# A change to a kernel

A Trainium2 kernel in Tile for eight cores. Each change is traced through the code before it is run; then its result is given, and at the end why.

## The inputs

From the reference program:

~~~python
D_MODEL = 1024
BATCH = 1
SEQ = 512
DEPTH = 2
CHUNK = 64
N_MIXERS = 2
EPS = 1e-6
A_HEADS = 16
A_HEAD_DIM = 64
A_KV_HEADS = 2
A_GROUP = A_HEADS // A_KV_HEADS
A_WINDOW = 128
A_WINDOW_CHUNKS = A_WINDOW // CHUNK
ROPE_THETA = 500000.0
ROPE_DIM = A_HEAD_DIM // 4
A_Q_COLS = A_HEADS * A_HEAD_DIM
A_KV_COLS = A_KV_HEADS * A_HEAD_DIM
A_IN_COLS = A_Q_COLS + 2 * A_KV_COLS
R_HEADS = 4
R_QK_DIM = D_MODEL // R_HEADS
R_V_DIM = 2 * D_MODEL // R_HEADS
R_ROT_BASE = 10000.0
R_QK_COLS = R_HEADS * R_QK_DIM
R_V_COLS = R_HEADS * R_V_DIM
R_IN_COLS = 2 * R_QK_COLS + 2 * R_V_COLS
D_FF = 2816
CONV_WIDTH = 3
N_A_LAYERS = (DEPTH + 1) // 2
N_B_LAYERS = DEPTH // 2
kernel_name = "hybrid_swa_sink_retention_convffn"
_drawn_inputs = setup_float32
def setup_float32(seed: int = 0) -> dict:
    key = jax.random.key(0)
    ks = jax.random.split(key, 14)
    f32 = jnp.float32
    def w(k, shape, fan_in):
        return jax.random.normal(k, shape, f32) * (fan_in ** -0.5)
    return {
        "x": jax.random.normal(ks[0], (BATCH, SEQ, D_MODEL), f32),
        "norm1_g": 1.0 + 0.02 * jax.random.normal(ks[1], (DEPTH, D_MODEL), f32),
        "norm2_g": 1.0 + 0.02 * jax.random.normal(ks[2], (DEPTH, D_MODEL), f32),
        "attn_w_qkv": w(ks[3], (N_A_LAYERS, D_MODEL, A_IN_COLS), D_MODEL),
        "attn_w_o": w(ks[4], (N_A_LAYERS, A_Q_COLS, D_MODEL), A_Q_COLS),
        "attn_q_gain": 1.0 + 0.02 * jax.random.normal(ks[5], (N_A_LAYERS, A_HEAD_DIM), f32),
        "attn_k_gain": 1.0 + 0.02 * jax.random.normal(ks[6], (N_A_LAYERS, A_HEAD_DIM), f32),
        "attn_sinks": 0.5 * jax.random.normal(ks[7], (N_A_LAYERS, A_HEADS), f32),
        "ret_w_in": w(ks[8], (N_B_LAYERS, D_MODEL, R_IN_COLS), D_MODEL),
        "ret_w_o": w(ks[9], (N_B_LAYERS, R_V_COLS, D_MODEL), R_V_COLS),
        "ffn_w_up": w(ks[10], (DEPTH, D_MODEL, 2 * D_FF), D_MODEL),
        "ffn_conv_w": w(ks[11], (DEPTH, CONV_WIDTH, 1, 2 * D_FF), CONV_WIDTH),
        "ffn_conv_b": 0.01 * jax.random.normal(ks[12], (DEPTH, 2 * D_FF), f32),
        "ffn_w_down": w(ks[13], (DEPTH, D_FF, D_MODEL), D_FF),
    }
def setup_float32(seed=0):
    import zlib
    import numpy as np
    out = dict(_drawn_inputs(seed))
    spreads = {}
    factors = {'attn_q_gain': 8.0,
     'attn_k_gain': 8.0,
     'attn_sinks': 8.0,
     'ffn_conv_b': 4.667,
     'norm2_g': 2.923}
    for name, (base, spread) in spreads.items():
        noise = np.random.default_rng([zlib.crc32(name.encode()), seed]).standard_normal(out[name].shape)
        drawn = base * np.exp(spread * noise) if base else spread * noise
        out[name] = __import__('jax').numpy.asarray(drawn.astype(out[name].dtype))
    for name, factor in factors.items():
        out[name] = (out[name] * factor).astype(out[name].dtype)
    return out
def setup_inputs():
    return {k: jnp.asarray(v).astype(jnp.bfloat16) for k, v in setup_float32(0).items()}
~~~

## The kernel

This version passes the check below. Parts that the changes do not touch are left out, as marked.

~~~python
import math
import numpy as np
import concourse.bass as bass
from concourse import mybir
BF = mybir.dt.bfloat16
F32 = mybir.dt.float32
F16 = mybir.dt.float16
ALU = mybir.AluOpType
AF = mybir.ActivationFunctionType
AX = mybir.AxisListType
P = 128
T = 512
D = 1024
NH = 2
TH = T // NH
KT = D // P
EPS = 1e-6
C = 8
FF = 2816
FS = FF // C
MP = [128, 128, 96]
SL = [8, 8, 6]
ALL = ("core_a", "core_b", "hbm")
def input_shard_spec():
    return {
        "attn_w_o": (None, None, ALL),
        "ret_w_o": (None, None, ALL),
        "ffn_w_down": (None, None, ALL),
    }
def _host_tables():
    import ml_dtypes
    f = np.float32
    bf = ml_dtypes.bfloat16
    pos = np.arange(T, dtype=f)
    inv = np.power(f(500000.0), -np.arange(8, dtype=f) * f(2.0) / f(16.0)).astype(f)
    ang = pos[:, None] * inv[None, :]
    ca, sa = np.cos(ang).astype(f), np.sin(ang).astype(f)
    arot = np.concatenate([ca, ca, -sa, sa], axis=1)
    arot = arot.reshape(4, P, 32).transpose(1, 0, 2).reshape(P, 128)
    inv = np.power(f(10000.0), -np.arange(128, dtype=f) * f(2.0) / f(256.0)).astype(f)
    ang = inv[:, None] * pos[None, :]
    rc, rs = np.cos(ang), np.sin(ang)
    ident = np.eye(P, dtype=f)
    pairs = np.zeros((P, 4), f)
    for r in range(C):
        pairs[r, r // 2] = 1
    cb = np.concatenate([ident, np.ones((P, P), f), pairs], axis=1).astype(bf)
    rr = np.concatenate([rc, rs], axis=1).astype(bf)
    lg = np.log1p(-np.power(f(2.0), f(-5.0) - np.arange(4, dtype=f))).astype(f)
    s = np.arange(P)[:, None]
    t = np.arange(T)[None, :]
    ok = (s // 64) <= (t // 64)
    dec = np.where(ok[None], np.exp(lg[:, None, None] * np.abs(t - s)[None].astype(f)), 0.0) / 16.0
    return arot.astype(f), cb, rr, dec.astype(f)
def kernel(tc, ins, outs):
    nc = tc.nc
    out = outs[0]
    x = ins["x"]
    arot_np, cb_np, rr_np, dec_np = _host_tables()
    arot_d = nc.inline_tensor(arot_np, name="arot_tab")
    cb_d = nc.inline_tensor(cb_np, name="cb_tab")
    rr_d = nc.inline_tensor(rr_np, name="rr_tab")
    dec_d = nc.inline_tensor(dec_np, name="dec_tab")
    sp, ac = nc.sync, nc.scalar
    V, A, PE, G = nc.vector, nc.scalar, nc.tensor, nc.gpsimd
    pid_s = sp.partition_id()
    pid_a = ac.partition_id()
    from contextlib import ExitStack
    es = ExitStack()
    with es:
        ET = mybir.EngineType
        es.enter_context(tc.manual_schedule(engines={ET.PE, ET.DVE, ET.Activation, ET.Pool}))
        cp = es.enter_context(tc.sbuf_pool(name="cp", bufs=1))
        wk = es.enter_context(tc.sbuf_pool(name="wk", bufs=2))
        early_cm = tc.sbuf_pool(name="early", bufs=1)
        ea = early_cm.__enter__()
        pm = es.enter_context(tc.psum_pool(name="pm", bufs=5))
        pst = es.enter_context(tc.psum_pool(name="pst", bufs=2))
        pw = es.enter_context(tc.psum_pool(name="pw", bufs=1))
        def ct(name, shape, dt=BF, tag=None):
            return cp.tile(shape, dt, name=name, tag=tag or name)
        def et(name, shape, dt=BF, bufs=2):
            return ea.tile(shape, dt, name=name, tag=name, bufs=bufs)
        def mm(o, l, r, st, sp_):
            PE.matmul(o, l, r, start=st, stop=sp_)
        wz = ct("wz", [P, 512])
        V.memset(wz[:], 0.0)
        wps = pw.tile([P, 512], F32, name="warm")
        def warm(n, w=512):
            ps = wps
            for _ in range(n):
                mm(ps[:, 0:w], wz[:, 0:P], wz[:, 0:w], True, True)
        xt = [et(f"xt{i}", [P, D], bufs=1) for i in range(4)]
        wq = et("wq", [P, KT, 256], bufs=1)
        wo = ct("wo", [P, KT, P])
        cb = ct("cb", [P, 260])
        arot = ct("arot", [P, 4, 32], F32)
        rr = ct("rr", [P, 2, T])
        dec = ct("dec", [P, T], F32)
        xown = ct("xown", [P, 4, P])
        wup = [[ct(f"wup0{ab}", [P, KT, FS]) for ab in range(2)], None]
        wdn = [ct("wdn0", [P, 22, P]), None]
        wri = [ct(f"wri{n}", [P, KT, 256]) for n in range(4)]
        wro = ct("wro", [P, 16, P])
        grow = ct("grow", [11, P])
        crow = ct("crow", [16, FS])
        Gt = ct("Gt", [P, 2, 16])
        gcr = ct("gcr", [P, 2])
        gcol = ct("gcol", [P, 2], F32)
        grot = ct("grot", [P, 2, 32], F32)
        arg = ct("arg", [P, 4, 2, 32], F32)
        sk = ct("sk", [P, 2])
        ident = cb[:, 0:128]
        ones = cb[:, 128:256]
        pairs = cb[0:8, 256:260]
        sp.dma_start(out=cb[:], in_=cb_d[:, :])
        for i in range(2):
            sp.dma_start(out=xt[i][:], in_=x[0, i * P:(i + 1) * P, :])
        wqd = ins["attn_w_qkv"]
        kv_a = pid_a // 4
        ac.dma_start(out=wq[:, :, 0:128], in_=wqd[0, :, bass.ds(pid_a * 128, 128)].rearrange("(k p) c -> p k c", p=P))
        ac.dma_start(out=wq[:, :, 128:192], in_=wqd[0, :, bass.ds(kv_a * 64 + 1024, 64)].rearrange("(k p) c -> p k c", p=P))
        ac.dma_start(out=wq[:, :, 192:256], in_=wqd[0, :, bass.ds(kv_a * 64 + 1152, 64)].rearrange("(k p) c -> p k c", p=P))
        sp.dma_start(out=grow[0:8, :], in_=ins["norm1_g"][0, :].rearrange("(k c) -> k c", c=P))
        for i in range(2, 4):
            sp.dma_start(out=xt[i][:], in_=x[0, i * P:(i + 1) * P, :])
        for a, nm_ in enumerate(("attn_q_gain", "attn_k_gain")):
            sp.dma_start(out=Gt[:, a, :], in_=ins[nm_][0:1, 0:16].broadcast_to([P, 16]))
            for b in range(2):
                sp.dma_start(out=gcr[b * 64:b * 64 + 64, a:a + 1], in_=ins[nm_][0:1, :].rearrange("o c -> c o"))
        sp.dma_start(out=arot[:], in_=arot_d[:, :].rearrange("p (t c) -> p t c", c=32))
        sp.dma_start(out=sk[:], in_=ins["attn_sinks"][0:1, bass.ds(pid_s * 2, 2)].broadcast_to([P, 2]))
        sp.dma_start(out=wo[:], in_=ins["attn_w_o"][0].rearrange("(p k) c -> p k c", p=P))
        sp.dma_start(out=xown[:], in_=x[0, :, bass.ds(pid_s * 128, 128)].rearrange("(t p) c -> p t c", p=P))
        sp.dma_start(out=grow[8:9, :], in_=ins["norm2_g"][0:1, bass.ds(pid_s * 128, 128)])
        sp.dma_start(out=grow[9:10, :], in_=ins["norm1_g"][1:2, bass.ds(pid_s * 128, 128)])
        sp.dma_start(out=grow[10:11, :], in_=ins["norm2_g"][1:2, bass.ds(pid_s * 128, 128)])
        def load_up(l):
            for ab in range(2):
                sp.dma_start(out=wup[l][ab][:],
                             in_=ins["ffn_w_up"][l, :, bass.ds(pid_s * FS + ab * FF, FS)].rearrange("(k p) c -> p k c", p=P))
        def load_down(l):
            src = ins["ffn_w_down"][l].rearrange("(r q) c -> r q c", r=C)
            for j in range(3):
                sp.dma_start(out=wdn[l][:, 8 * j:8 * j + SL[j], :],
                             in_=src[:, j * P:j * P + MP[j], :].rearrange("r (p a) c -> r p a c", p=16))
        wrd = ins["ret_w_in"]
        hd_s = pid_s // 2
        def gate(dst, src):
            G.tensor_copy(dst, src)
        def load_ri(n, src=None):
            if src is not None:
                gate(wri[n][0:1, 0, 0:1], src)
            off = [hd_s * 256, hd_s * 256 + 1024, pid_s * 256 + 2048, pid_s * 256 + 4096][n]
            sp.dma_start(out=wri[n][:], in_=wrd[0, :, bass.ds(off, 256)].rearrange("(k p) c -> p k c", p=P))
        def load_rd(src):
            gate(rr[0:1, 0, 0:1], src)
            gate(dec[0:1, 0:1], src)
            sp.dma_start(out=rr[:], in_=rr_d[:, :].rearrange("p (a t) -> p a t", a=2))
            sp.dma_start(out=dec[:], in_=dec_d[bass.ds(hd_s, 1), :, :].rearrange("o p t -> (o p) t"))
        def load_ro(src):
            gate(wro[0:1, 0, 0:1], src)
            sp.dma_start(out=wro[:], in_=ins["ret_w_o"][0].rearrange("(k p) c -> p k c", p=P))
        load_up(0)
        load_ri(1)
        load_ri(0)
        for l in range(2):
            for ab in range(2):
                r0 = l * 8 + ab * 4
                sp.dma_start(out=crow[r0:r0 + 3, :], in_=ins["ffn_conv_w"][l, :, 0, bass.ds(pid_s * FS + ab * FF, FS)])
                sp.dma_start(out=crow[r0 + 3:r0 + 4, :], in_=ins["ffn_conv_b"][l:l + 1, bass.ds(pid_s * FS + ab * FF, FS)])
        load_down(0)
        warm(11)
        tg = pm.tile([P, 16], BF, name="mm")
        PE.transpose(tg[:, 0:8], grow[0:8, :], ident[0:8, 0:8])
        gc1 = ct("gc1", [P, 8], F32)
        V.tensor_copy(gc1[:], tg[:, 0:8])
        nsk = ct("nsk", [P, 2], F32)
        skf = ct("skf", [P, 2], F32)
# ... lines 180 to 183 left out
        V.memset(mexp[:, 1, :], -1.0)
        mexp8 = ct("mexp8", [P, 8], F32)
        V.memset(mexp8[:], -0.5)
        epsD = ct("epsD", [P, 2], F32)
        V.memset(epsD[:, 0:1], D * EPS)
        V.memset(epsD[:, 1:2], 512 * EPS)
        dgt = ct("dg", [P, 3, 3, P])
        dg = [dgt, dgt]
        wqs = et("wqs", [P, KT, 256], F16, bufs=1)
        id16 = ct("id16", [P, P], F16)
        go = ct("go", [P, NH, KT, TH])
        gx = [ct("gx0", [P, NH, C, TH]), ct("gx1", [P, NH, C, TH]), None]
        gst = [ct(f"gst{i}", [C, NH, TH]) for i in range(4)]
        gh = [ct("gh0", [P, NH, 22, TH], tag="gh"), None]
# ... lines 198 to 201 left out
        def open_cc(shared, n):
            nonlocal cc
            cm = tc.collective(replica_groups=groups, shared_outs=shared, sems=n)
            cc = cm.__enter__()
            sems[:] = list(cc.sems)
            return cm
        cm1 = open_cc([go[:], gx[0][:], gx[1][:], gst[0][:], gst[1][:], gh[0][:]], 16)
        def send(dst, src, pat, **kw):
            s = sems.pop(0)
            inc = cc.remote_dma_broadcast_einops(dst, src, remote_sem=s, repeat=pat, **kw)
            return s, inc, dst
        def recv(tok):
            s, inc, dst = tok
            cc.wait_inc(s, inc, acquire=[dst])
        xT = et("xT", [P, KT, T], bufs=1)
        qkT = et("qkT", [P, 2, T], F16, bufs=1)
        Vo = et("Vo", [P, 4, 64], bufs=1)
        Ve = et("Ve", [P, 5, 64], bufs=1)
        V.memset(Ve[:, 0, :], 0.0)
        x1 = ct("x1", [P, T], F32, tag="x1")
# ... lines 222 to 226 left out
        vr = ct("vr", [P, 4, 256])
        g32 = ct("g32", [P, 3], F32)
        cw = ct("cw", [P, 3, 16], F32)
        ss = et("ss", [P, 4], F32, 1)
        rsv = et("rsv", [P, 4], F32, 1)
# ... lines 232 to 234 left out
        pqs, trs = {}, {}
        def x_sq(tt):
            junk = et("junk", [P, D], BF, 1)
            A.activation(junk[:], xt[tt][:], AF.Square, accum_out=ss[:, tt:tt + 1])
        def x_tr(tt):
            tr = pm.tile([P, KT, P], BF, name="mm")
            for k in range(KT):
                PE.transpose(tr[:, k, :], xt[tt][:, k * P:(k + 1) * P], ident)
            trs[tt] = tr
        def x_ev(tt, eng):
            (A.copy if eng is A else V.tensor_copy)(xT[:, :, tt * P:(tt + 1) * P], trs[tt][:])
        def x_st(tt):
            G.tensor_scalar(sqs[tt][:, :, 64:65], ss[:, tt:tt + 1].unsqueeze(1).broadcast_to([P, 3, 1]), 64 * EPS / D, 64 * EPS * EPS, ALU.mult, ALU.add)
            G.tensor_scalar(rsv[:, tt:tt + 1], ss[:, tt:tt + 1], 1.0 / D, EPS, ALU.mult, ALU.add)
            G.tensor_tensor(rsv[:, tt:tt + 1], rsv[:, tt:tt + 1], mhalf[:, 0:1], ALU.pow)
        def at_qkv(tt):
            pq = pm.tile([P, 256], F32, name="mm")
            for k in range(KT):
                mm(pq[:], xT[:, k, tt * P:(tt + 1) * P], wqs[:, k, :], k == 0, k == KT - 1)
            pqs[tt] = pq
        def n_sq(tt):
            A.activation(sqs[tt][:, :, 0:64], pqs[tt][:, 0:192].rearrange("p (a d) -> p a d", d=64), AF.Square)
        def n_v(tt):
            A.mul(Vo[:, tt, :], pqs[tt][:, 192:256], rsv[:, tt:tt + 1])
        def n_ve(tt):
            G.tensor_copy(Ve[0:64, tt, :], Vo[0:64, tt, :])
            G.tensor_copy(Ve[64:128, tt + 1, :], Vo[64:128, tt, :])
        def n_red(tt):
            V.tensor_reduce(r3s[tt][:], sqs[tt][:], AX.X, ALU.add)
            G.tensor_tensor(r3s[tt][:], r3s[tt][:], mhalf[:], ALU.pow)
        def n_rot(tt):
            h, i = tt // 2, tt % 2
            pq, qb, r3 = pqs[tt], qbs[h], r3s[tt]
            V.tensor_tensor(qb[:, i, 0:2, :], pq[:, 0:128].rearrange("p (a d) -> p a d", d=64),
                            r3[:, 0:2].unsqueeze(2).broadcast_to([P, 2, 64]), ALU.mult)
            V.tensor_scalar(qb[:, i, 2:4, :], pq[:, 128:192].unsqueeze(1).broadcast_to([P, 2, 64]), r3[:, 2:3], None, ALU.mult)
            t1 = et("t1", [P, 4, 16], F32)
            t2 = et("t2", [P, 4, 16], F32)
            q4 = qb[:, i, :, :].rearrange("p (a e) d -> p a e d", e=2)
            ar = lambda c, n: arg[:, tt, :, c:c + n].unsqueeze(2).broadcast_to([P, 2, 2, n])
            v4 = lambda t, c, n: t[:, :, c:c + n].rearrange("p (a e) d -> p a e d", e=2)
            V.tensor_tensor(v4(t1, 0, 16), q4[:, :, :, 0:16], ar(0, 16), ALU.mult)
            V.tensor_tensor(v4(t2, 0, 8), q4[:, :, :, 8:16], ar(16, 8), ALU.mult)
            V.tensor_tensor(v4(t2, 8, 8), q4[:, :, :, 0:8], ar(24, 8), ALU.mult)
            V.tensor_tensor(qb[:, i, :, 0:16], t1[:], t2[:], ALU.add)
        def s_tr(h):
            qb = qbs[h]
            tr = pm.tile([P, 2, 2, P], F16, name="mm")
            for i in range(2):
                for a in range(2):
                    PE.transpose(tr[:, a, i, :], qb[:, i, 2 * a:2 * a + 2, :].rearrange("p a d -> p (a d)"), id16[:])
            for a in range(2):
                A.activation(qkT[:, a, h * TH:(h + 1) * TH], tr[:, a, :, :].rearrange("p i t -> p (i t)"), AF.Copy, scale=gcol[:, a:a + 1])
        sst = [dict(mx=et("mx", [P, 2, 2], F32), nm=et("nm", [P, 2, 2], F32), sm=et("sm", [P, 2, 2], F32),
                    ex=et("ex", [P, 2, 2], F32), p=et("p", [P, 2, 2, P], BF), sc=[]) for _ in range(2)]
        def s_mm(h):
            for hd in range(2):
                s_ = pm.tile([P, 2, P], F32, name="mm")
                sst[h]["sc"].append(s_)
                q0, k0 = qkT[hd * 64:hd * 64 + 64, 0, :], qkT[hd * 64:hd * 64 + 64, 1, :]
                if h == 0:
                    V.memset(s_[0:64, 0, 64:128], -1e30)
                for i in range(2):
                    t0 = (2 * h + i) * P
                    mm(s_[64:128, i, :], q0[:, t0 + 64:t0 + 128], k0[:, t0:t0 + 128], True, True)
                    mm(s_[0:64, i, 0:64], q0[:, t0:t0 + 64], k0[:, t0:t0 + 64], True, True)
                    if t0:
                        mm(s_[0:64, i, 64:128], q0[:, t0:t0 + 64], k0[:, t0 - 64:t0], True, True)
        def s_max(h):
            t = sst[h]
            for hd in range(2):
                V.tensor_reduce(t["mx"][:, hd, :], t["sc"][hd][:], AX.X, ALU.max)
                V.tensor_scalar(t["nm"][:, hd, :], t["mx"][:, hd, :], -8.0, nsk[:, hd:hd + 1], ALU.mult, ALU.min)
        def s_exp(h, hd):
            t = sst[h]
            for i in range(2):
                A.activation(t["p"][:, hd, i, :], t["sc"][hd][:, i, :], AF.Exp, bias=t["nm"][:, hd, i:i + 1], scale=8.0,
                             accum_out=t["sm"][:, hd, i:i + 1])
            A.activation(t["ex"][:, hd, :], t["nm"][:, hd, :], AF.Exp, bias=skf[:, hd:hd + 1])
        def s_nrm(h, hd):
            t = sst[h]
            sm = t["sm"][:, hd, :]
            V.tensor_tensor(sm, sm, t["ex"][:, hd, :], ALU.add)
            V.reciprocal(sm, sm)
            for i in range(2):
                V.tensor_scalar(t["p"][:, hd, i, :], t["p"][:, hd, i, :], t["sm"][:, hd, i:i + 1], None, ALU.mult)
        def o_tr(h):
            p_ = sst[h]["p"]
            tr = pm.tile([P, 2, 2, P], BF, name="mm")
            for hd in range(2):
                for i in range(2):
                    PE.transpose(tr[:, hd, i, :], p_[:, hd, i, :], ident)
            pT = et("pT", [P, 2, 2, P], BF)
            V.tensor_copy(pT[:], tr[:])
            sst[h]["pT"] = pT
        def o_pv(h):
            pT = sst[h]["pT"]
            po = pm.tile([P, 2, P], F32, name="mm")
            for hd in range(2):
                o = po[hd * 64:hd * 64 + 64, :, :]
                for i in range(2):
                    tt = 2 * h + i
                    mm(o[:, i, 64:128], Vo[:, tt, :], pT[:, hd, i, 64:128], True, True)
                    mm(o[:, i, 0:64], Ve[:, tt, :], pT[:, hd, i, 0:64], True, True)
            oT = wk.tile([P, TH], BF, name="oT")
            A.copy(oT[:], po[:].rearrange("p i t -> p (i t)"))
            return send(go[:, h, :, :], oT[:], "R (p a) f -> S (R p) a f", sizes={"p": 16}), oT
        xg_t = {}
        def out_mm(h, tok):
            recv(tok)
            ps = pm.tile([P, TH], F32, name="mm")
            for i in range(2):
                tt = 2 * h + i
                mm(ps[:, i * P:(i + 1) * P], xown[:, tt, :], ident, i == 0, False)
            for k in range(KT):
                mm(ps[:], wo[:, k, :], go[:, h, k, :], False, k == KT - 1)
            return ps
        def xu_pay(h, ps, xprev, xn, gi):
            sl = slice(h * TH, (h + 1) * TH)
            pay = wk.tile([P, TH], BF, name="pay")
            sq = wk.tile([P, TH], BF, name="sqx")
            if xprev is None:
                V.tensor_scalar(pay[:], ps[:], g32[:, gi:gi + 1], None, ALU.mult)
                A.activation(sq[:], ps[:], AF.Square)
                V.tensor_copy(xn[:, sl], ps[:])
            else:
                V.scalar_tensor_tensor(pay[:], ps[:], g32[:, gi:gi + 1], xg_t[h][:], ALU.mult, ALU.add)
                V.tensor_tensor(xn[:, sl], ps[:], xprev[:, sl], ALU.add)
                A.activation(sq[:], xn[:, sl], AF.Square)
            return send(gx[gi][:, h, :, :], pay[:], "R p f -> S p R f"), sq
        def xu_st(h, xn, sq, sti, gnext=None):
            sl = slice(h * TH, (h + 1) * TH)
            st = pst.tile([P, TH], F32, name="st")
            mm(st[0:1, :], ones[:, 0:1], sq[:], True, True)
            pay2 = wk.tile([1, TH], BF, name="pay2")
            A.copy(pay2[:], st[0:1, :])
            tok = send(gst[sti][:, h, :], pay2[:], "R p f -> S (R p) f")
            if gnext is not None:
                xg_t[h] = wk.tile([P, TH], F32, name="xg")
                A.mul(xg_t[h][:], xn[:, sl], g32[:, gnext:gnext + 1])
            return tok, pay2
        def rs_a(h, tok, sti, sq=False):
            if tok is not None:
                recv(tok)
            st = pst.tile([P, 2], F32, name="st")
            for i in range(2):
                mm(st[:, i:i + 1], gst[sti][:, h, i * P:(i + 1) * P], ones[0:8, 0:1], True, True)
            n = 2 if sq else 1
            xe = wk.tile([P, 2], F32, name="xe")
            A.activation(xe[:], st[:], AF.Identity, bias=epsD[:, 0:1])
            rb = wk.tile([P, n, 2], BF, name=f"rb{n}")
            G.tensor_tensor(rb[:], xe[:].unsqueeze(1).broadcast_to([P, n, 2]), mexp[:, 0:n, :], ALU.pow)
            return rb
        def rs_b(rb, n):
            bc = pst.tile([P, n, TH], F32, name="st")
            for a in range(n):
                for i in range(2):
                    mm(bc[:, a, i * P:(i + 1) * P], rb[:, a, i:i + 1].broadcast_to([P, P]), ident, True, True)
            r = wk.tile([P, n, TH], F32, name=f"rstd{n}")
            A.copy(r[:], bc[:])
            return r
        class Up:
            def __init__(self, l, h, gi):
                self.l, self.h, self.gi = l, h, gi
                self.b, self.cb, self.ta, self.ga, self.toks = {}, {}, {}, {}, []
                self.o = 2 + h * TH
                self.up = lambda j: u[l][0:MP[j], 2 * j:2 * j + 2, :]
                self.c = lambda j, ab, tap: cw[0:MP[j], j, l * 8 + ab * 4 + tap:l * 8 + ab * 4 + tap + 1]
            def mm(self, j, ab):
                if ab == 0:
                    self.b[j] = pm.tile([P, 2, TH], F32, name="mm")
                for k in range(KT):
                    mm(self.b[j][0:MP[j], ab, :], wup[self.l][ab][:, k, j * P:j * P + MP[j]], gx[self.gi][:, self.h, k, :], k == 0, k == KT - 1)
            def ev(self, j):
                o, mp = self.o, MP[j]
                V.tensor_tensor(self.up(j)[:, :, o:o + TH], self.b[j][0:mp, :, :], self.r[0:mp, 0, :].unsqueeze(1).broadcast_to([mp, 2, TH]), ALU.mult)
                self.ta[j] = wk.tile([P, TH], F32, name="cva")
                A.mul(self.ta[j][0:mp, :], self.up(j)[:, 0, o:o + TH], self.c(j, 0, 2))
            def cbm(self, j):
                mp, o = MP[j], self.o
                self.cb[j] = pm.tile([P, TH], F32, name="mm")
                for tap in range(3):
                    mm(self.cb[j][0:mp, :], dg[self.l][0:mp, j, tap, 0:mp], self.up(j)[:, 1, o - 2 + tap:o - 2 + tap + TH], tap == 0, tap == 2)
            def tap(self, j):
                mp, o = MP[j], self.o
                ta = self.ta[j]
                V.scalar_tensor_tensor(ta[0:mp, :], self.up(j)[:, 0, o - 1:o - 1 + TH], self.c(j, 0, 1), ta[0:mp, :], ALU.mult, ALU.add)
                V.scalar_tensor_tensor(ta[0:mp, :], self.up(j)[:, 0, o - 2:o - 2 + TH], self.c(j, 0, 0), ta[0:mp, :], ALU.mult, ALU.add)
                self.ga[j] = wk.tile([P, TH], BF, name="ga")
                A.activation(self.ga[j][0:mp, :], ta[0:mp, :], AF.Gelu, bias=self.c(j, 0, 3))
            def prod(self, j):
                mp = MP[j]
                hb = wk.tile([P, TH], BF, name=f"hb{j}")
                V.scalar_tensor_tensor(hb[0:mp, :], self.cb[j][0:mp, :], self.c(j, 1, 3), self.ga[j][0:mp, :], ALU.add, ALU.mult)
                self.toks.append(send(gh[self.l][:, self.h, 8 * j:8 * j + SL[j], :], hb[0:mp, :], "R (p a) f -> S (R p) a f", sizes={"p": 16}))
        def make_diag(l):
            for j in range(3):
                for tap in range(3):
                    c0 = l * 8 + 4 + tap
                    G.tensor_scalar(dg[l][0:MP[j], j, tap, :], ident[0:MP[j], :], cw[0:MP[j], j, c0:c0 + 1], None, ALU.mult)
        def ffn_up(l, toks, gi, sti, mid=lambda: None, fill=lambda: None):
            ua, ub = Up(l, 0, gi), Up(l, 1, gi)
            recv(toks[0][0])
            ua.mm(0, 0)
            rb = rs_a(0, toks[0][1], sti)
            ua.mm(0, 1)
            ua.mm(1, 0)
            ua.r = rs_b(rb, 1)
            ua.ev(0)
            mid()
            ua.mm(1, 1)
            ua.ev(1)
            ua.tap(0)
            ua.mm(2, 0)
            ua.cbm(0)
            ua.prod(0)
            ua.mm(2, 1)
            ua.ev(2)
            ua.cbm(1)
            ua.tap(1)
            ua.prod(1)
            fill()
            recv(toks[1][0])
            ub.mm(0, 0)
            rb = rs_a(1, toks[1][1], sti)
            ua.cbm(2)
            ua.tap(2)
            ub.mm(0, 1)
            ua.prod(2)
            ub.r = rs_b(rb, 1)
            ub.ev(0)
            ub.mm(1, 0)
            ub.mm(1, 1)
            ub.ev(1)
            ub.tap(0)
            ub.mm(2, 0)
            ub.cbm(0)
            ub.prod(0)
            ub.mm(2, 1)
            ub.ev(2)
            ub.cbm(1)
            ub.tap(1)
            ub.prod(1)
            return ua, ub
        def up_tail(ub):
            ub.cbm(2)
            ub.tap(2)
            ub.prod(2)
        def down_mm(l, h, ps, j, tok):
            recv(tok)
            for k in range(8 * j, 8 * j + SL[j]):
                mm(ps[:], wdn[l][:, k, :], gh[l][:, h, k, :], k == 0, k == 21)
        class Ret:
            def __init__(self, h):
                self.h = h
                self.sl = slice(h * TH, (h + 1) * TH)
                self.b = {}
            def proj(self, n):
                h = self.h
                self.b[n] = pm.tile([P, 2, TH], F32, name="mm")
                for m in range(2):
                    for k in range(KT):
                        if n == 2:
                            mm(self.b[n][:, m, :], gx[1][:, h, k, m * P:(m + 1) * P], wri[2][:, k, :], k == 0, k == KT - 1)
                        else:
                            mm(self.b[n][:, m, :], wri[n][:, k, m * P:(m + 1) * P], gx[1][:, h, k, :], k == 0, k == KT - 1)
# ... lines 501 to 514 left out
            def vev(self):
                A.copy(vr[:, 2 * self.h:2 * self.h + 2, :], self.b[2][:])
            def gev(self):
                self.gs = lt("gs", [P, 2, TH], F32)
                self.th = lt("th", [P, 2, TH], F32)
                V.tensor_tensor(self.gs[:], self.b[3][:], self.r[:, 0, :].unsqueeze(1).broadcast_to([P, 2, TH]), ALU.mult)
                A.activation(self.th[:], self.gs[:], AF.Tanh, scale=0.5)
            def gate(self):
                V.scalar_tensor_tensor(self.gs[:], self.th[:], 1.0, self.gs[:], ALU.add, ALU.mult)
            def score(self):
# ... lines 525 to 527 left out
                for j in range(self.nj):
                    lo = max(0, j * P - h * TH)
                    n = TH - lo
                    ps = pm.tile([P, TH], F32, name="mm")
# ... lines 532 to 537 left out
            def pv(self):
                h = self.h
                pay = lt("payr", [P, 2, TH], BF)
                self.sq = lt("sqo", [P, 2, TH], BF)
                bank = pm.tile([P, 2, TH], F32, name="mm")
                for m in range(2):
                    for j in range(self.nj):
                        sd, lo, n = self.sds[j]
                        mm(bank[:, m, lo:TH], vr[:, j, m * P:(m + 1) * P], sd[:, 0:n], j == 0, j == self.nj - 1)
                V.scalar_tensor_tensor(pay[:], self.gs[:], 0.5 * math.sqrt(512.0), bank[:], ALU.mult, ALU.mult)
                A.activation(self.sq[:], bank[:], AF.Square)
                self.tg = send(late["gr"][:, h, :, :, :], pay[:], "R p m f -> S p R m f")
            def stat(self):
                st = pst.tile([P, TH], F32, name="st")
                for m in range(2):
                    mm(st[0:1, :], ones[:, 0:1], self.sq[:, m, :], m == 0, m == 1)
                pay2 = wk.tile([1, TH], BF, name="pay2")
                A.copy(pay2[:], st[0:1, :])
                self.ts = send(gst[2][:, self.h, :], pay2[:], "R p f -> S (R p) f")
            def out_st(self):
                h = self.h
                recv(self.ts)
                st = pst.tile([P, 2, 4], F32, name="st")
                for i in range(2):
                    mm(st[:, i, :], gst[2][:, h, i * P:(i + 1) * P], pairs, True, True)
                xe = wk.tile([P, 8], F32, name="xe8")
                A.activation(xe[:], st[:].rearrange("p i a -> p (i a)"), AF.Identity, bias=epsD[:, 1:2])
                self.rt = wk.tile([P, 8], F32, name="rt8")
                G.tensor_tensor(self.rt[:], xe[:], mexp8[:], ALU.pow)
            def out(self):
# ... lines 568 to 570 left out
                for i in range(2):
                    bank = pm.tile([P, 4, P], F32, name="mm")
# ... lines 573 to 577 left out
                ps = pm.tile([P, TH], F32, name="mm")
                acc = [None, None]
                for a in range(4):
                    for i in range(2):
                        nx = wk.tile([P, P], BF if a == 3 else F32, name=f"racb{i}" if a == 3 else f"rac{i}")
                        sc_ = self.rt[:, 4 * i + a:4 * i + a + 1]
                        if acc[i] is None:
                            V.tensor_scalar(nx[:], banks[i][:, a, :], sc_, None, ALU.mult)
                        else:
                            V.scalar_tensor_tensor(nx[:], banks[i][:, a, :], sc_, acc[i][:], ALU.mult, ALU.add)
                        acc[i] = nx
                for i in range(2):
                    mm(ps[:, i * P:(i + 1) * P], acc[i][:], ident, True, True)
                return ps
        def fin_mm(h, pss, j, toks):
            recv(toks[j])
            for i in range(2):
                for k in range(8 * j, 8 * j + SL[j]):
                    mm(pss[i][:], gh[1][:, h, k, i * P:(i + 1) * P], wdn[1][:, k, :], False, k == 21)
        def fin_res(h):
            pss = [pm.tile([P, P], F32, name="mm") for _ in range(2)]
            for i in range(2):
                tt = 2 * h + i
                mm(pss[i][:], x3b[:, tt * P:(tt + 1) * P], ident, True, False)
            return pss
        def fin_out(h, pss):
            for i in range(2):
                tt = 2 * h + i
                fo = wk.tile([P, P], BF, name="fo")
                V.tensor_copy(fo[:], pss[i][:])
                tok = send(late["gf"][:, tt, :, :], fo[:], "R p f -> S p R f")
                recv(tok)
                sp.dma_start(out=out[0, tt * P:(tt + 1) * P, :], in_=late["gf"][:, tt, :, :].rearrange("p r f -> p (r f)"))
        H2 = range(NH)
        V.tensor_copy(id16[:], ident)
        x_sq(0)
        x_tr(0)
        x_ev(0, V)
        x_sq(1)
        x_tr(1)
        x_ev(1, V)
        x_st(0)
        x_st(1)
        x_tr(2)
        x_ev(2, A)
        for k in range(KT):
            V.tensor_scalar(wqs[:, k, :], wq[:, k, :], gc1[:, k:k + 1], None, ALU.mult)
        at_qkv(0)
        at_qkv(1)
        for c_, d_, n_ in ((0, 0, 16), (16, 8, 8), (24, 0, 8)):
            G.tensor_copy(grot[:, :, c_:c_ + n_], Gt[:, :, d_:d_ + n_])
        G.tensor_tensor(arg[:], arot[:].unsqueeze(2).broadcast_to([P, 4, 2, 32]), grot[:].unsqueeze(1).broadcast_to([P, 4, 2, 32]), ALU.mult)
        x_sq(2)
        n_sq(0)
        n_red(0)
        n_v(0)
        x_tr(3)
        x_ev(3, V)
        n_sq(1)
        n_red(1)
        n_v(1)
        x_st(2)
        at_qkv(2)
        at_qkv(3)
        n_rot(0)
        n_sq(2)
        n_red(2)
        n_v(2)
        x_sq(3)
        n_rot(1)
        G.tensor_copy(gcol[:], gcr[:])
        G.memset(gcol[0:16, :], 1.0)
        G.memset(gcol[64:80, :], 1.0)
        G.tensor_scalar(nsk[:], sk[:], -1.0, None, ALU.mult)
        G.tensor_copy(skf[:], sk[:])
        x_st(3)
        s_tr(0)
        s_mm(0)
        n_sq(3)
        n_red(3)
        n_v(3)
        n_rot(2)
        n_ve(0)
        n_ve(1)
        s_max(0)
        s_exp(0, 0)
        s_exp(0, 1)
        n_rot(3)
        s_nrm(0, 0)
        s_nrm(0, 1)
        s_tr(1)
        o_tr(0)
        n_ve(2)
        n_ve(3)
        s_mm(1)
        a = [None, None]
        a[0], oT = o_pv(0)
        s_max(1)
        s_exp(1, 0)
        s_exp(1, 1)
        s_nrm(1, 0)
        s_nrm(1, 1)
        o_tr(1)
        a[1], oT = o_pv(1)
        tg = pm.tile([P, 16], BF, name="mm")
        PE.transpose(tg[:, 0:11], grow[0:11, :], ident[0:11, 0:11])
        V.tensor_scalar(g32[:], tg[:, 8:11], 32.0, None, ALU.mult)
        tg = pm.tile([P, 3, 16], BF, name="mm")
        for j in range(3):
            PE.transpose(tg[0:MP[j], j, :], crow[:, j * P:j * P + MP[j]], ident[0:16, 0:16])
        V.tensor_copy(cw[:, 0:2, :], tg[:, 0:2, :])
        V.tensor_copy(cw[0:96, 2, :], tg[0:96, 2, :])
        A.activation(skf[0:1, 0:1], mhalf[0:1, 0:1], AF.Gelu)
        early_cm.__exit__(None, None, None)
        la = es.enter_context(tc.sbuf_pool(name="late", bufs=1))
        def lt(name, shape, dt=BF, bufs=2):
            return la.tile(shape, dt, name=name, tag=name, bufs=bufs)
        wup[1] = [lt(f"wup1{ab}", [P, KT, FS], bufs=1) for ab in range(2)]
        wdn[1] = lt("wdn1", [P, 22, P], bufs=1)
        b = [[None, None], [None, None]]
        ps = out_mm(0, a[0])
        b[0][0], sq = xu_pay(0, ps, None, x1, 0)
        b[0][1], _ = xu_st(0, x1, sq, 0, 1)
        make_diag(0)
        ps = out_mm(1, a[1])
        b[1][0], sq = xu_pay(1, ps, None, x1, 0)
        b[1][1], p2 = xu_st(1, x1, sq, 0, 1)
        load_rd(p2[0:1, 0:1])
        load_ri(2, p2[0:1, 0:1])
        load_ri(3, p2[0:1, 0:1])
        ua, ub = ffn_up(0, b, 0, 0)
        psa = pm.tile([P, TH], F32, name="mm")
        for j in range(2):
            down_mm(0, 0, psa, j, ua.toks[j])
# ... lines 712 to 715 left out
        psb = pm.tile([P, TH], F32, name="mm")
        down_mm(0, 1, psb, 0, ub.toks[0])
        d[0][1], _ = xu_st(0, x2, sq, 1, 2)
        down_mm(0, 1, psb, 1, ub.toks[1])
        down_mm(0, 1, psb, 2, ub.toks[2])
        d[1][0], sq = xu_pay(1, psb, x1, x2, 1)
        d[1][1], p2 = xu_st(1, x2, sq, 1, 2)
        for t_ in (*wup[1], wdn[1]):
            gate(t_[0:1, 0, 0:1], p2[0:1, 0:1])
        load_ro(p2[0:1, 0:1])
        load_up(1)
        load_down(1)
        e0, e1 = Ret(0), Ret(1)
        recv(d[0][0])
        e0.proj(1)
        rb = rs_a(0, d[0][1], 1, True)
# ... lines 732 to 741 left out
        late["gf"] = ct("gf", [P, 4, C, P], tag="go")
        gx[2] = ct("gx2", [P, NH, C, TH], tag="gx0")
        gh[1] = ct("gh1", [P, NH, 22, TH], tag="gh")
        late["x3"] = ct("x3", [P, T], F32, tag="x1")
        u[1] = ct("u1", [P, 6, T + 2], tag="u")
        G.memset(u[1][:, :, 0:2], 0.0)
        make_diag(1)
        cm2 = open_cc([late["gr"][:], late["gf"][:], gx[2][:], gst[2][:], gst[3][:], gh[1][:]], 18)
        es.callback(lambda: cm2.__exit__(None, None, None))
        e0.proj(3)
        e0.gev()
        e0.score()
        e0.gate()
        e1.proj(1)
        rb = rs_a(1, None, 1, True)
# ... lines 757 to 766 left out
        e1.score()
        e1.gate()
        e0.out_st()
        ps = e0.out()
# ... lines 771 to 776 left out
        def mid():
            e1.out_st()
            ps = e1.out()
            g[1][0], mid.sq = xu_pay(1, ps, x2, late["x3"], 2)
        def fill():
            g[1][1], _ = xu_st(1, late["x3"], mid.sq, 3)
            A.copy(x3b[:, TH:T], late["x3"][:, TH:T])
# ... lines 784 to 795 left out
~~~

## The check

Each version is built for the chip and then run in the instruction-level simulator with its race detector on. The run must end, and the outputs must be finite and agree with the reference within bounds. A version can fail by a data race, a semaphore race, a deadlock, NaN or inf, wrong values, a read of memory that it has not written, or a refusal by the build. The simulator fills memory that was never written with NaN and refuses most reads of bytes that still belong to an earlier tile. Tile gives a tile its slot at its first write; tiles of one tag take their slots in the order in which the code first writes them, while other ready work may be reordered; a deadlock over slots is found when the kernel is built. The race detector takes semaphore waits and drains, with what follows from them, as order. Queue order serves between TensorE's matmuls and transposes, except in the row-tile case below; on another engine it does not order a compute instruction's write after an earlier compute instruction's read, whatever the distance. It also counts as data races, when nothing orders them, two engines on one PSUM bank and 32-partition quadrant, reads included; two matmuls from different row tiles of one tiling mode into one bank and quadrant; and two Pool instructions in which different Q7 cores both read or both write the same 16 partitions, the cores being counted from each operand's start partition. A wait on an engine's compute instruction covers its earlier compute instructions. Most reads of SBUF or PSUM bytes last written under another tensor's name are refused, padding included.

## Change 1, to the kernel above

~~~diff
--- before.py
+++ after.py
@@ -51,13 +51,13 @@
     t = np.arange(T)[None, :]
     ok = (s // 64) <= (t // 64)
     dec = np.where(ok[None], np.exp(lg[:, None, None] * np.abs(t - s)[None].astype(f)), 0.0) / 16.0
-    return arot.astype(f), cb, rr, dec.astype(f)
+    cb = np.concatenate([cb, np.ascontiguousarray(arot.astype(f)).view(bf)], axis=1)
+    return cb, rr, dec.astype(f)
 def kernel(tc, ins, outs):
     nc = tc.nc
     out = outs[0]
     x = ins["x"]
-    arot_np, cb_np, rr_np, dec_np = _host_tables()
-    arot_d = nc.inline_tensor(arot_np, name="arot_tab")
+    cb_np, rr_np, dec_np = _host_tables()
     cb_d = nc.inline_tensor(cb_np, name="cb_tab")
     rr_d = nc.inline_tensor(rr_np, name="rr_tab")
     dec_d = nc.inline_tensor(dec_np, name="dec_tab")
@@ -93,8 +93,7 @@
         xt = [et(f"xt{i}", [P, D], bufs=1) for i in range(4)]
         wq = et("wq", [P, KT, 256], bufs=1)
         wo = ct("wo", [P, KT, P])
-        cb = ct("cb", [P, 260])
-        arot = ct("arot", [P, 4, 32], F32)
+        cb = ct("cb", [P, 516])
         rr = ct("rr", [P, 2, T])
         dec = ct("dec", [P, T], F32)
         xown = ct("xown", [P, 4, P])
@@ -102,10 +101,9 @@
         wdn = [ct("wdn0", [P, 22, P]), None]
         wri = [ct(f"wri{n}", [P, KT, 256]) for n in range(4)]
         wro = ct("wro", [P, 16, P])
-        grow = ct("grow", [11, P])
+        grow = ct("grow", [13, P])
         crow = ct("crow", [16, FS])
         Gt = ct("Gt", [P, 2, 16])
-        gcr = ct("gcr", [P, 2])
         gcol = ct("gcol", [P, 2], F32)
         grot = ct("grot", [P, 2, 32], F32)
         arg = ct("arg", [P, 4, 2, 32], F32)
@@ -113,6 +111,7 @@
         ident = cb[:, 0:128]
         ones = cb[:, 128:256]
         pairs = cb[0:8, 256:260]
+        arot = cb[:, 260:516].bitcast(F32).rearrange("p (t c) -> p t c", c=32)
         sp.dma_start(out=cb[:], in_=cb_d[:, :])
         for i in range(2):
             sp.dma_start(out=xt[i][:], in_=x[0, i * P:(i + 1) * P, :])
@@ -121,20 +120,23 @@
         ac.dma_start(out=wq[:, :, 0:128], in_=wqd[0, :, bass.ds(pid_a * 128, 128)].rearrange("(k p) c -> p k c", p=P))
         ac.dma_start(out=wq[:, :, 128:192], in_=wqd[0, :, bass.ds(kv_a * 64 + 1024, 64)].rearrange("(k p) c -> p k c", p=P))
         ac.dma_start(out=wq[:, :, 192:256], in_=wqd[0, :, bass.ds(kv_a * 64 + 1152, 64)].rearrange("(k p) c -> p k c", p=P))
+        for a, nm_ in enumerate(("attn_q_gain", "attn_k_gain")):
+            ac.dma_start(out=Gt[:, a, :], in_=ins[nm_][0:1, 0:16].broadcast_to([P, 16]))
         sp.dma_start(out=grow[0:8, :], in_=ins["norm1_g"][0, :].rearrange("(k c) -> k c", c=P))
         for i in range(2, 4):
             sp.dma_start(out=xt[i][:], in_=x[0, i * P:(i + 1) * P, :])
         for a, nm_ in enumerate(("attn_q_gain", "attn_k_gain")):
-            sp.dma_start(out=Gt[:, a, :], in_=ins[nm_][0:1, 0:16].broadcast_to([P, 16]))
-            for b in range(2):
-                sp.dma_start(out=gcr[b * 64:b * 64 + 64, a:a + 1], in_=ins[nm_][0:1, :].rearrange("o c -> c o"))
-        sp.dma_start(out=arot[:], in_=arot_d[:, :].rearrange("p (t c) -> p t c", c=32))
+            sp.dma_start(out=grow[11 + a:12 + a, :].rearrange("o (e d) -> o e d", e=2),
+                         in_=ins[nm_][0:1, :].unsqueeze(1).broadcast_to([1, 2, 64]))
+        sp.dma_start(out=grow[8:10, :], in_=ins["norm2_g"][0:2, bass.ds(pid_s * 128, 128)])
+        sp.dma_start(out=grow[10:11, :], in_=ins["norm1_g"][1:2, bass.ds(pid_s * 128, 128)])
         sp.dma_start(out=sk[:], in_=ins["attn_sinks"][0:1, bass.ds(pid_s * 2, 2)].broadcast_to([P, 2]))
+        for ab in range(2):
+            c_ = bass.ds(pid_s * FS + ab * FF, FS)
+            sp.dma_start(out=crow[ab * 6:ab * 6 + 6, :], in_=ins["ffn_conv_w"][:, :, 0, c_].rearrange("l t c -> (l t) c"))
+            sp.dma_start(out=crow[12 + ab * 2:14 + ab * 2, :], in_=ins["ffn_conv_b"][:, c_])
         sp.dma_start(out=wo[:], in_=ins["attn_w_o"][0].rearrange("(p k) c -> p k c", p=P))
         sp.dma_start(out=xown[:], in_=x[0, :, bass.ds(pid_s * 128, 128)].rearrange("(t p) c -> p t c", p=P))
-        sp.dma_start(out=grow[8:9, :], in_=ins["norm2_g"][0:1, bass.ds(pid_s * 128, 128)])
-        sp.dma_start(out=grow[9:10, :], in_=ins["norm1_g"][1:2, bass.ds(pid_s * 128, 128)])
-        sp.dma_start(out=grow[10:11, :], in_=ins["norm2_g"][1:2, bass.ds(pid_s * 128, 128)])
         def load_up(l):
             for ab in range(2):
                 sp.dma_start(out=wup[l][ab][:],
@@ -164,11 +166,6 @@
         load_up(0)
         load_ri(1)
         load_ri(0)
-        for l in range(2):
-            for ab in range(2):
-                r0 = l * 8 + ab * 4
-                sp.dma_start(out=crow[r0:r0 + 3, :], in_=ins["ffn_conv_w"][l, :, 0, bass.ds(pid_s * FS + ab * FF, FS)])
-                sp.dma_start(out=crow[r0 + 3:r0 + 4, :], in_=ins["ffn_conv_b"][l:l + 1, bass.ds(pid_s * FS + ab * FF, FS)])
         load_down(0)
         warm(11)
         tg = pm.tile([P, 16], BF, name="mm")
@@ -187,8 +184,7 @@
         epsD = ct("epsD", [P, 2], F32)
         V.memset(epsD[:, 0:1], D * EPS)
         V.memset(epsD[:, 1:2], 512 * EPS)
-        dgt = ct("dg", [P, 3, 3, P])
-        dg = [dgt, dgt]
+        dg = [ct("dg0", [P, 3, 3, P]), None]
         wqs = et("wqs", [P, KT, 256], F16, bufs=1)
         id16 = ct("id16", [P, P], F16)
         go = ct("go", [P, NH, KT, TH])
@@ -399,7 +395,7 @@
                 self.b, self.cb, self.ta, self.ga, self.toks = {}, {}, {}, {}, []
                 self.o = 2 + h * TH
                 self.up = lambda j: u[l][0:MP[j], 2 * j:2 * j + 2, :]
-                self.c = lambda j, ab, tap: cw[0:MP[j], j, l * 8 + ab * 4 + tap:l * 8 + ab * 4 + tap + 1]
+                self.c = lambda j, ab, tap: ccol(l, j, ab, tap)
             def mm(self, j, ab):
                 if ab == 0:
                     self.b[j] = pm.tile([P, 2, TH], F32, name="mm")
@@ -427,11 +423,13 @@
                 hb = wk.tile([P, TH], BF, name=f"hb{j}")
                 V.scalar_tensor_tensor(hb[0:mp, :], self.cb[j][0:mp, :], self.c(j, 1, 3), self.ga[j][0:mp, :], ALU.add, ALU.mult)
                 self.toks.append(send(gh[self.l][:, self.h, 8 * j:8 * j + SL[j], :], hb[0:mp, :], "R (p a) f -> S (R p) a f", sizes={"p": 16}))
-        def make_diag(l):
-            for j in range(3):
+        def ccol(l, j, ab, tap):
+            c_ = 12 + ab * 2 + l if tap == 3 else ab * 6 + l * 3 + tap
+            return cw[0:MP[j], j, c_:c_ + 1]
+        def make_diag(l, js):
+            for j in js:
                 for tap in range(3):
-                    c0 = l * 8 + 4 + tap
-                    G.tensor_scalar(dg[l][0:MP[j], j, tap, :], ident[0:MP[j], :], cw[0:MP[j], j, c0:c0 + 1], None, ALU.mult)
+                    V.tensor_scalar(dg[l][0:MP[j], j, tap, :], ident[0:MP[j], :], ccol(l, j, 1, tap), None, ALU.mult)
         def ffn_up(l, toks, gi, sti, mid=lambda: None, fill=lambda: None):
             ua, ub = Up(l, 0, gi), Up(l, 1, gi)
             recv(toks[0][0])
@@ -618,75 +616,80 @@
         x_ev(1, V)
         x_st(0)
         x_st(1)
+        for c_, d_, n_ in ((0, 0, 16), (16, 8, 8), (24, 0, 8)):
+            G.tensor_copy(grot[:, :, c_:c_ + n_], Gt[:, :, d_:d_ + n_])
+        G.tensor_tensor(arg[:], arot.unsqueeze(2).broadcast_to([P, 4, 2, 32]), grot[:].unsqueeze(1).broadcast_to([P, 4, 2, 32]), ALU.mult)
         x_tr(2)
+        for k in range(KT):
+            if k < 6:
+                V.tensor_scalar(wqs[:, k, :], wq[:, k, :], gc1[:, k:k + 1], None, ALU.mult)
+            else:
+                A.mul(wqs[:, k, :], wq[:, k, :], gc1[:, k:k + 1])
         x_ev(2, A)
-        for k in range(KT):
-            V.tensor_scalar(wqs[:, k, :], wq[:, k, :], gc1[:, k:k + 1], None, ALU.mult)
         at_qkv(0)
         at_qkv(1)
-        for c_, d_, n_ in ((0, 0, 16), (16, 8, 8), (24, 0, 8)):
-            G.tensor_copy(grot[:, :, c_:c_ + n_], Gt[:, :, d_:d_ + n_])
-        G.tensor_tensor(arg[:], arot[:].unsqueeze(2).broadcast_to([P, 4, 2, 32]), grot[:].unsqueeze(1).broadcast_to([P, 4, 2, 32]), ALU.mult)
-        x_sq(2)
         n_sq(0)
         n_red(0)
-        n_v(0)
+        x_sq(2)
         x_tr(3)
         x_ev(3, V)
         n_sq(1)
         n_red(1)
+        x_sq(3)
+        x_st(2)
+        n_v(0)
         n_v(1)
-        x_st(2)
         at_qkv(2)
         at_qkv(3)
+        tg = pm.tile([P, 16], BF, name="mm")
+        PE.transpose(tg[:, 0:13], grow[0:13, :], ident[0:13, 0:13])
         n_rot(0)
         n_sq(2)
         n_red(2)
-        n_v(2)
-        x_sq(3)
+        V.tensor_scalar(g32[:, 0:1], tg[:, 8:9], 32.0, None, ALU.mult)
+        V.tensor_scalar(g32[:, 1:2], tg[:, 10:11], 32.0, None, ALU.mult)
+        V.tensor_scalar(g32[:, 2:3], tg[:, 9:10], 32.0, None, ALU.mult)
+        V.tensor_copy(gcol[:], tg[:, 11:13])
+        V.memset(gcol[0:16, :], 1.0)
+        V.memset(gcol[64:80, :], 1.0)
         n_rot(1)
-        G.tensor_copy(gcol[:], gcr[:])
-        G.memset(gcol[0:16, :], 1.0)
-        G.memset(gcol[64:80, :], 1.0)
+        n_sq(3)
+        n_red(3)
+        s_tr(0)
+        s_mm(0)
+        x_st(3)
         G.tensor_scalar(nsk[:], sk[:], -1.0, None, ALU.mult)
         G.tensor_copy(skf[:], sk[:])
-        x_st(3)
-        s_tr(0)
-        s_mm(0)
-        n_sq(3)
-        n_red(3)
+        n_v(2)
         n_v(3)
+        tg = pm.tile([P, 3, 16], BF, name="mm")
+        for j in range(3):
+            PE.transpose(tg[0:MP[j], j, :], crow[:, j * P:j * P + MP[j]], ident[0:16, 0:16])
         n_rot(2)
-        n_ve(0)
-        n_ve(1)
         s_max(0)
         s_exp(0, 0)
         s_exp(0, 1)
         n_rot(3)
+        n_ve(0)
+        n_ve(1)
+        n_ve(2)
+        n_ve(3)
         s_nrm(0, 0)
         s_nrm(0, 1)
         s_tr(1)
         o_tr(0)
-        n_ve(2)
-        n_ve(3)
         s_mm(1)
         a = [None, None]
         a[0], oT = o_pv(0)
         s_max(1)
         s_exp(1, 0)
         s_exp(1, 1)
+        V.tensor_copy(cw[:, 0:2, :], tg[:, 0:2, :])
+        V.tensor_copy(cw[0:96, 2, :], tg[0:96, 2, :])
         s_nrm(1, 0)
         s_nrm(1, 1)
         o_tr(1)
         a[1], oT = o_pv(1)
-        tg = pm.tile([P, 16], BF, name="mm")
-        PE.transpose(tg[:, 0:11], grow[0:11, :], ident[0:11, 0:11])
-        V.tensor_scalar(g32[:], tg[:, 8:11], 32.0, None, ALU.mult)
-        tg = pm.tile([P, 3, 16], BF, name="mm")
-        for j in range(3):
-            PE.transpose(tg[0:MP[j], j, :], crow[:, j * P:j * P + MP[j]], ident[0:16, 0:16])
-        V.tensor_copy(cw[:, 0:2, :], tg[:, 0:2, :])
-        V.tensor_copy(cw[0:96, 2, :], tg[0:96, 2, :])
         A.activation(skf[0:1, 0:1], mhalf[0:1, 0:1], AF.Gelu)
         early_cm.__exit__(None, None, None)
         la = es.enter_context(tc.sbuf_pool(name="late", bufs=1))
@@ -694,14 +697,17 @@
             return la.tile(shape, dt, name=name, tag=name, bufs=bufs)
         wup[1] = [lt(f"wup1{ab}", [P, KT, FS], bufs=1) for ab in range(2)]
         wdn[1] = lt("wdn1", [P, 22, P], bufs=1)
+        dg[1] = lt("dg1", [P, 3, 3, P], bufs=1)
         b = [[None, None], [None, None]]
         ps = out_mm(0, a[0])
         b[0][0], sq = xu_pay(0, ps, None, x1, 0)
         b[0][1], _ = xu_st(0, x1, sq, 0, 1)
-        make_diag(0)
+        make_diag(0, [0, 1])
         ps = out_mm(1, a[1])
         b[1][0], sq = xu_pay(1, ps, None, x1, 0)
         b[1][1], p2 = xu_st(1, x1, sq, 0, 1)
+        make_diag(0, [2])
+        make_diag(1, [0, 1, 2])
         load_rd(p2[0:1, 0:1])
         load_ri(2, p2[0:1, 0:1])
         load_ri(3, p2[0:1, 0:1])
@@ -720,8 +726,10 @@
         down_mm(0, 1, psb, 2, ub.toks[2])
         d[1][0], sq = xu_pay(1, psb, x1, x2, 1)
         d[1][1], p2 = xu_st(1, x2, sq, 1, 2)
-        for t_ in (*wup[1], wdn[1]):
+        for t_ in wup[1]:
             gate(t_[0:1, 0, 0:1], p2[0:1, 0:1])
+        for j in range(3):
+            gate(wdn[1][0:1, 8 * j, 0:1], p2[0:1, 0:1])
         load_ro(p2[0:1, 0:1])
         load_up(1)
         load_down(1)
@@ -745,7 +753,6 @@
         late["x3"] = ct("x3", [P, T], F32, tag="x1")
         u[1] = ct("u1", [P, 6, T + 2], tag="u")
         G.memset(u[1][:, :, 0:2], 0.0)
-        make_diag(1)
         cm2 = open_cc([late["gr"][:], late["gf"][:], gx[2][:], gst[2][:], gst[3][:], gh[1][:]], 18)
         es.callback(lambda: cm2.__exit__(None, None, None))
         e0.proj(3)
~~~

### Trace

1. Hunks in order.
- `_host_tables`: arot is viewed as bf16 and appended to cb. `cb` becomes [P, 516], and `arot` is a float32 bitcast of columns 260:516.
- `grow` grows from 11 to 13 rows. `gcr` goes.
- DMAs: Gt moves to the ac queue, q and k gains go to grow rows 11 and 12, norm2_g fills rows 8:10, norm1_g row 10. crow is regrouped.
- `dg`: one tile per layer, the second in the late pool.
- `ccol` replaces the cw index. `make_diag` moves from G to V and takes `js`.
- Main body: grot/arg earlier; wqs scaling split between V and A; n_v, n_ve, x_sq and x_st calls moved; the two tg transposes earlier (pm tag "mm", 5 slots).
- Late part: diag calls moved, gates on wdn[1] become three.

2. Tables. arot is [128, 128] float32, so its view is [128, 256] bf16, and 260 + 256 = 516. The bitcast starts at byte 520 of the row, a multiple of 4, as the Trainium skill's operand alignment rule requires of float32. The view "p (t c)" with c=32 gives [P, 4, 32]. Writer: `sp.dma_start(out=cb[:], in_=cb_d[:, :])`, same tensor name. Closed.

3. grow indices. `grow[8:10, :]` holds norm2[0] and norm2[1]; row 10 holds norm1[1]. Column 8 goes to g32 0, column 10 to g32 1, column 9 to g32 2. The old order was norm2[0], norm1[1], norm2[1], so each gain matches. The gains in rows 11 and 12 are repeated twice along 128 columns, so the transpose gives columns 11 and 12 with the gain on partitions 0-63 and again on 64-127, what gcr held. `V.tensor_copy(gcol[:], tg[:, 11:13])` takes them, and the memsets of 0:16 and 64:80 follow on V. The earlier `tg[:, 0:8]` transpose still reads rows 0:8 only.

4. crow indices. Rows ab*6 + l*3 + tap run 0 to 11: first 0 (ab 0, l 0, tap 0), middle 6 (ab 1, l 0, tap 0), last 11. Biases: 12 + ab*2 + l, 12 to 15. `ccol` uses the same two formulas. The source "l t c -> (l t) c" merges evenly, because l steps three taps. Closed.

5. Does the early `tg` for crow starve the pm slots? Live tiles at its first write: pq2, pq3, sc0[0], sc0[1]. The s_tr(0) tile is released by the ACT scaled copies, so tg is the fifth. Then s_tr(1) takes a slot freed by n_rot(2), o_tr(0) one freed by n_rot(3), s_mm(1) two freed by s_exp(0, ·), and o_pv(0) one freed by s_tr(1)'s copies or the pT copy. If slots are instead taken in rotation, o_pv(0) waits for tg itself, which the cw copies release; on V these come after s_max(1), which needs only s_mm(1), earlier on PE. No cycle. The grow tg: live are pq0 to pq3 and x_tr(3), whose `x_ev(3, V)` comes earlier; in rotation it needs pq0, released by n_rot(0) and n_v(0), neither of which reads tg. No cycle.

6. The moved statistics. `x_st(tt)` is the printed writer of column 64: `G.tensor_scalar(sqs[tt][:, :, 64:65], ss[:, tt:tt + 1]...)`. `n_sq(tt)` writes `sqs[tt][:, :, 0:64]`. `n_red(tt)` runs `V.tensor_reduce(r3s[tt][:], sqs[tt][:], AX.X, ALU.add)`, over the whole tile, column 64 included. So x_st(tt) has to come before n_red(tt) in the code. Trips:
- tt=0: x_st(0) stands before at_qkv(0), n_red(0) later. Fine.
- tt=1: x_st(1) likewise.
- tt=2: x_sq(2), then x_sq(3), `x_st(2)`, at_qkv(2), n_red(2). Fine.
- tt=3: the new text reads `n_rot(1)`, `n_sq(3)`, `n_red(3)`, `s_tr(0)`, `s_mm(0)`, `x_st(3)`. The reduce comes first, the write of column 64 afterwards.

7. Can something else have filled sqs[3] column 64? The old order had `x_st(3)` before `s_tr(0)` and `n_red(3)` after it. No printed line other than x_st writes that column. The allocation of sqs lies in left-out lines (near 232 to 234), so an alias between sqs entries or a fill there cannot be excluded. With a tile per index, the form the indexing suggests, the reduce reads three never-written float32 per partition. Dependencies follow code order, so Tile would order x_st(3) after the reduce as a write after read, not before it. The simulator holds NaN there, or another tile's bytes, and the read is met at n_red(3).

8. What would follow: r3s[3] feeds the pow on G, then n_rot(3), qb, scores and so on, so NaN would spread. The read itself comes first.

9. Other moves. `n_v(2)` and `n_v(3)` read rsv after x_st(2) and x_st(3) in the new text. n_ve(0..3) follows all four n_v calls and precedes o_pv(0); rows 64:128 of n_ve(0) write Ve slot 1, rows 0:64 of n_ve(1) the other half of it, as needed. `arg` reads Gt and cb after their DMAs.

10. `A.mul(wqs[:, k, :], wq[:, k, :], gc1[:, k:k + 1])` for k = 6 and 7 uses a [P, 1] float32 pointer scale, which the skill's ScalarE page allows. `dg[1]` is first written by `make_diag(1, [0, 1, 2])` after `early_cm.__exit__`, from ident and cw, both filled. cw rows 96:128 for j=2 are unused because MP[2] is 96. The wdn[1] gates touch columns 0, 8 and 16, one per load_down piece. All close.

11. Weighing. The layouts, slots and new operands close. The one fault is certain on every schedule unless a left-out line fills or aliases column 64 of sqs[3]: n_red(3) reads it before x_st(3) writes it. The forecast is a refused read of never-written memory at that reduce; NaN on the way is the second reading.

Verdict before the run: it reads memory that it has not written, or goes out of bounds (chance of passing: 8 in 100).

### Result

The version produced NaN or inf.

~~~text
concourse.bass_interp.WorkerFailure: Worker process crashed during simulation: 1 (exit code 1), 2 (exit code 1), 3 (exit code 1), 4 (exit code 1), 5 (exit code 1), 7 (exit code 1)
Worker 1 raised bass_rust.NonfiniteError: cb_tab has 946 nan elements, 1.4322916666666665%
(The other workers' errors are in this exception's `raised`, and on stderr.)
~~~

## Trying a fix

The message finds 946 NaN elements in `cb_tab`: 946 of 128 x 516 = 66048 is the printed 1.4323%. The change's `np.ascontiguousarray(arot.astype(f)).view(bf)` cuts each float32 angle into two bfloat16 elements, and the low half is arbitrary mantissa bits. With bits 7 to 14 all set it reads as NaN or inf. `cb_d` is declared and copied as bfloat16, which exposes these halves. The shared table must be declared and copied as float32; paired bfloat16 zeros and ones are finite float32 patterns. This keeps one DMA, unlike restoring `arot_d`. Step 6's fault is separate and certain from the printed order, likely not yet shown: `n_red(3)` reads column 64 of `sqs[3]` before `x_st(3)` writes it, so `x_st(3)` must precede it.

~~~diff
--- before.py
+++ after.py
@@ -52,5 +52,5 @@
     ok = (s // 64) <= (t // 64)
     dec = np.where(ok[None], np.exp(lg[:, None, None] * np.abs(t - s)[None].astype(f)), 0.0) / 16.0
-    cb = np.concatenate([cb, np.ascontiguousarray(arot.astype(f)).view(bf)], axis=1)
+    cb = np.concatenate([np.ascontiguousarray(cb).view(f), arot.astype(f)], axis=1)
     return cb, rr, dec.astype(f)
 def kernel(tc, ins, outs):
@@ -113,5 +113,5 @@
         pairs = cb[0:8, 256:260]
         arot = cb[:, 260:516].bitcast(F32).rearrange("p (t c) -> p t c", c=32)
-        sp.dma_start(out=cb[:], in_=cb_d[:, :])
+        sp.dma_start(out=cb[:].bitcast(F32), in_=cb_d[:, :])
         for i in range(2):
             sp.dma_start(out=xt[i][:], in_=x[0, i * P:(i + 1) * P, :])
@@ -654,9 +654,9 @@
         V.memset(gcol[64:80, :], 1.0)
         n_rot(1)
+        x_st(3)
         n_sq(3)
         n_red(3)
         s_tr(0)
         s_mm(0)
-        x_st(3)
         G.tensor_scalar(nsk[:], sk[:], -1.0, None, ALU.mult)
         G.tensor_copy(skf[:], sk[:])
~~~

The table becomes [128, 258] float32, 130 words of paired constants and 128 angles, all finite. The copy has equal dtypes and moves the same 1032 bytes per partition, so `ident`, `ones`, `pairs` and `arot` keep their bytes. `x_st(3)` now follows `x_sq(3)` and precedes `n_red(3)`. Space is unchanged. The risks are the bitcast on a DMA destination, subnormal words made by the identity's pairs, and a fault not yet reached; together they weigh less than the two closed faults. Chance of passing: 82 in 100.

The patched version passed the check.

The run confirms that the float32 table and the moved `x_st(3)` pass together; neither hunk ran alone, nor on a chip. The table hunk only quiets the check: the same bytes reach `cb`. The moved call mends a code order, and nothing of the change is given up. "Certain from the printed order" holds for the order only: that column 64 is unwritten rests on the left-out `sqs`. What the try calls float32 angles are cosines and sines.

## Why change 1 failed

The rule that decides is the simulator's check for non-finite numbers in what a DMA reads, in the dtype of the view it is read through; the DMA reads `cb_d[:, :]` with no bitcast, so as bf16, and the message shows the check on `cb_tab`. In the kernel before the change `arot_tab` was a float32 table of sines and cosines, all finite in that dtype.

The only printed reader of columns 260:516 is the float32 bitcast, so no printed instruction computes with those halves as bf16 numbers. On a chip the same bytes would arrive and be read back as float32; only the checker objects.

The trace in hindsight. The forecast missed the cause: it named a read at `n_red(3)`, while the message names the table. Step 2 ended "Closed" on alignment and shape; it did not ask what the bf16 view's bits are as numbers. Step 11's "The layouts, slots and new operands close" and "The one fault" are false for the same reason.

Steps 6 and 7 describe a second fault by code order: `n_red(3)` precedes `x_st(3)`, the only printed writer of column 64. The message neither confirms nor refutes it, and no run tested it alone. It rests on the left-out allocation of `sqs`. The patched version does not have it: `x_st(3)` now stands before `n_sq(3)` and `n_red(3)`.

To carry over. When a change packs float32 bytes into a constant table declared bf16, check whether the halves read as bf16 numbers can be NaN or inf, since the simulator tests what a DMA reads in the dtype of the view it reads through, which is the declared dtype where there is no bitcast; packing the bf16 part into a float32 table also needs that check.
